# A change to a kernel

A Trainium2 kernel in raw Bass. Each change is traced through the code before it is run; then its result is given, and at the end why.

## The inputs

From the reference program:

~~~python
D_MODEL = 1024
BATCH = 1
SEQ = 2048
DEPTH = 1
CHUNK = 64
HEAD_DIM = 64
EPS = 1e-6
SWA_Q_HEADS = 8
SWA_KV_HEADS = 2
SWA_GROUP = SWA_Q_HEADS // SWA_KV_HEADS
WINDOW = 128
WINDOW_CHUNKS = WINDOW // CHUNK
SB_HEADS = 8
SB_BLOCK = 128
NUM_BUCKETS = 32
MAX_DISTANCE = 128
N_GROUPS = 4
EXPERTS_PER_GROUP = 8
N_EXPERTS = N_GROUPS * EXPERTS_PER_GROUP
TOP_K = 2
D_EXPERT = 512
ROW_BLOCK = 128
A_Q_WIDTH = SWA_Q_HEADS * HEAD_DIM
A_KV_WIDTH = SWA_KV_HEADS * HEAD_DIM
B_WIDTH = SB_HEADS * HEAD_DIM
N_BRANCH = 2
IN_WIDTHS = [A_Q_WIDTH, A_KV_WIDTH, A_KV_WIDTH, B_WIDTH, B_WIDTH, B_WIDTH, N_BRANCH * D_MODEL]
IN_WIDTH = sum(IN_WIDTHS)
IN_SPLITS = [int(v) for v in np.cumsum(IN_WIDTHS)[:-1]]
kernel_name = "hybrid_swa_stickbreak_hmoe_block"
_drawn_inputs = setup_inputs
def setup_inputs(seed: int = 0) -> dict:
    key = jax.random.key(seed)
    ks = jax.random.split(key, 20)
    f32 = jnp.float32
    nrm = lambda k, shape, scale: jax.random.normal(k, shape, f32) * scale
    return {
        "x": nrm(ks[0], (BATCH, SEQ, D_MODEL), 1.0),
        "norm_mix_g": 1.0 + nrm(ks[1], (DEPTH, D_MODEL), 0.02),
        "w_in": nrm(ks[2], (DEPTH, D_MODEL, IN_WIDTH), D_MODEL ** -0.5),
        "b_gate": nrm(ks[3], (DEPTH, N_BRANCH * D_MODEL), 0.02),
        "qa_norm_g": 1.0 + nrm(ks[4], (DEPTH, HEAD_DIM), 0.02),
        "ka_norm_g": 1.0 + nrm(ks[5], (DEPTH, HEAD_DIM), 0.02),
        "sinks": nrm(ks[6], (DEPTH, SWA_Q_HEADS), 0.5),
        "rel_bias_table": nrm(ks[7], (NUM_BUCKETS, SWA_Q_HEADS), 0.1),
        "w_proj_a": nrm(ks[8], (DEPTH, A_Q_WIDTH, D_MODEL), A_Q_WIDTH ** -0.5),
        "w_proj_b": nrm(ks[9], (DEPTH, B_WIDTH, D_MODEL), B_WIDTH ** -0.5),
        "w_out": nrm(ks[10], (DEPTH, D_MODEL, D_MODEL), D_MODEL ** -0.5),
        "norm_ffn_g": 1.0 + nrm(ks[11], (DEPTH, D_MODEL), 0.02),
        "w_group": nrm(ks[12], (DEPTH, D_MODEL, N_GROUPS), D_MODEL ** -0.5),
        "b_group": nrm(ks[13], (DEPTH, N_GROUPS), 0.01),
        "w_router": nrm(ks[14], (DEPTH, D_MODEL, N_EXPERTS), D_MODEL ** -0.5),
        "b_router": nrm(ks[15], (DEPTH, N_GROUPS, EXPERTS_PER_GROUP), 0.01),
        "w1": nrm(ks[16], (DEPTH, N_EXPERTS, D_MODEL, D_EXPERT), D_MODEL ** -0.5),
        "w3": nrm(ks[17], (DEPTH, N_EXPERTS, D_MODEL, D_EXPERT), D_MODEL ** -0.5),
        "w2": nrm(ks[18], (DEPTH, N_EXPERTS, D_EXPERT, D_MODEL), D_EXPERT ** -0.5),
    }
def setup_inputs(seed=0):
    import zlib
    import numpy as np
    out = dict(_drawn_inputs(seed))
    spreads = {}
    factors = {'b_gate': 5.142,
     'qa_norm_g': 8.0,
     'ka_norm_g': 7.195,
     'sinks': 8.0,
     'rel_bias_table': 3.117,
     'b_group': 14.067,
     'b_router': 4.218}
    for name, (base, spread) in spreads.items():
        noise = np.random.default_rng([zlib.crc32(name.encode()), seed]).standard_normal(out[name].shape)
        drawn = base * np.exp(spread * noise) if base else spread * noise
        out[name] = __import__('jax').numpy.asarray(drawn.astype(out[name].dtype))
    for name, factor in factors.items():
        out[name] = (out[name] * factor).astype(out[name].dtype)
    return out
~~~

## The kernel

This version passes the check below. Parts that the changes do not touch are left out, as marked.

~~~python
from contextlib import ExitStack
import numpy as np
import concourse.bass as bass
from concourse import mybir
F32 = mybir.dt.float32
F32R = mybir.dt.float32r
BF16 = mybir.dt.bfloat16
I32 = mybir.dt.int32
ACT = mybir.ActivationFunctionType
ALU = mybir.AluOpType
AX = mybir.AxisListType
P = 128
D = 1024
S = 2048
# ... lines 15 to 19 left out
HD = 64
# ... lines 21 to 23 left out
NG = 16
# ... lines 25 to 29 left out
F = 512
KF = F // P
MAXB = 2 * S // P + NE
TRASH = S
OUT_ROWS = S + P
# ... lines 35 to 39 left out
    def __init__(self, eng, sem, base=0):
        self.eng, self.sem, self.base, self.n = eng, sem, base, 0
# ... lines 42 to 45 left out
def norm_and_values(nc, x, g, ident_d, wv_d, hT_hi, hT_lo, vhl):
    with ExitStack() as c:
        sb = lambda n, s, d=F32: c.enter_context(nc.sbuf_tensor(n, s, d))
        used = []
        def sem(n):
            used.append(c.enter_context(nc.semaphore(n)))
            return used[-1]
# ... lines 53 to 56 left out
        g_bc = sb("nt_g", [P, D])
# ... lines 58 to 65 left out
        const_in = sem("nt_const_in")
# ... lines 67 to 76 left out
        def _(sp):
# ... lines 78 to 87 left out
            sp.dma_start(g_bc[:, :], g.partition_broadcast(P)).then_inc(const_in, 16)
            sp.dma_start(ident[:, :], ident_d).then_inc(const_in, 16)
# ... lines 90 to 110 left out
        def _(act):
# ... lines 112 to 123 left out
            def take_hi(n):
                act.wait_ge(transposed, n + 1)
                nc.scalar.copy(hT_hi[:, :, n * P:(n + 1) * P], pt[:, n % 2, :, :]).then_inc(hi_done, 1)
            def round_wv(q):
                act.wait_ge(wv_in[q % 2], (q // 2 + 1) * 16)
                nc.scalar.copy(wv_hi[:, 2 * q:2 * q + 2, :], wv[:, q % 2, :, :]).then_inc(wv_rounded, 1)
            def take_v(n):
# ... lines 131 to 133 left out
                nc.scalar.copy(vo[:, n % 2, :, 0, :], pv[:, n % 2, :, :]).then_inc(v_rounded, 1)
# ... lines 135 to 148 left out
        def _(dve):
            dve.wait_ge(const_in, 32)
            def normalise(n):
# ... lines 152 to 157 left out
                nc.vector.scalar_tensor_tensor(h[:, v, :], xt[:, n % NX, :], rstd[:, v:v + 1], g_bc[:, :],
                                               ALU.mult, ALU.mult).then_inc(h_ready, 1)
            def take_lo(n):
                dve.wait_ge(hi_done, n + 1)
                cols = slice(n * P, (n + 1) * P)
                nc.vector.tensor_tensor(hT_lo[:, :, cols], pt[:, n % 2, :, :], hT_hi[:, :, cols],
                                        ALU.subtract).then_inc(lo_done, 1)
            def split_wv(q):
                dve.wait_ge(wv_rounded, q + 1)
                nc.vector.tensor_tensor(wv_lo[:, 2 * q:2 * q + 2, :], wv[:, q % 2, :, :],
                                        wv_hi[:, 2 * q:2 * q + 2, :], ALU.subtract).then_inc(wv_split, 1)
            def split_v(n):
                dve.wait_ge(v_rounded, n + 1)
                nc.vector.tensor_tensor(vo[:, n % 2, :, 1, :], pv[:, n % 2, :, :], vo[:, n % 2, :, 0, :],
                                        ALU.subtract).then_inc(v_split, 1)
# ... lines 173 to 186 left out
        def _(pe):
            pe.wait_ge(const_in, 32)
# ... lines 189 to 195 left out
            def values(n):
# ... lines 197 to 199 left out
                rows = slice(n * P, (n + 1) * P)
                for k in range(KD):
                    if n == 0:
                        pe.wait_ge(wv_split, k // 2 + 1)
                    last = passes3(nc, pv[:, n % 2, :, :].rearrange("p h d -> p (h d)"), hT_hi[:, k, rows],
                                   hT_lo[:, k, rows], wv_hi[:, k, :], wv_lo[:, k, :], k == 0, k == KD - 1)
# ... lines 206 to 212 left out
def projection_and_banded_attention(nc, w_tiles, hT_hi, hT_lo, projF, qk_hi, qk_lo, hT_d, table, onehot, bias_z,
                                    g_q, g_k, sinks, ident_d, pair_ones, yaT, old_sems):
# ... lines 215 to 225 left out
    with ExitStack() as c:
        sb = lambda n, s, d=F32: c.enter_context(nc.sbuf_tensor(n, s, d))
        used = []
        def sem(n):
            used.append(c.enter_context(nc.semaphore(n)))
            return used[-1]
# ... lines 232 to 269 left out
        w_rounded, w_split = sem("ip_w_rounded"), sem("ip_w_split")
# ... lines 271 to 275 left out
        bias_in, const_in, prep = sem("ba_bias_in"), sem("ba_const_in"), sem("ba_prep")
# ... lines 277 to 292 left out
        def _(sp):
            def load_w(t):
                if t:
                    sp.wait_ge(w_split, t)
                sp.dma_start(w[:, :, :], w_tiles[t, :, :, :]).then_inc(w_in, 16)
# ... lines 298 to 306 left out
            def store_o(n):
                sp.wait_ge(o_ready, n + 1)
                sp.dma_start(yaT[:, :, n * P:(n + 1) * P].rearrange("t p s -> p t s"),
                             o[:, n % 2, :, :, :].rearrange("p t c s -> p t (c s)")).then_inc(o_stored[n % 2], 16)
            def unit(m):
                if m % NC_ == 2 and tile_of(m) + 2 < NTL:
                    load_w(tile_of(m) + 2)
                store_unit(m)
            load_w(0)
            for h2 in range(2):
                half = slice(h2 * CHUNK, (h2 + 1) * CHUNK)
                sp.dma_start(sink[half, 0, :], sinks[h2, :].partition_broadcast(CHUNK)).then_inc(const_in, 16)
                sp.dma_start(gq[half, :], g_q).then_inc(const_in, 16)
                sp.dma_start(gk[half, :], g_k).then_inc(const_in, 16)
            sp.dma_start(ident[:, :], ident_d).then_inc(const_in, 16)
            sp.dma_start(ones[:, :], pair_ones).then_inc(const_in, 16)
            load_w(1)
# ... lines 324 to 335 left out
        def _(pool):
# ... lines 337 to 347 left out
            for h2 in range(2):
                half = slice(h2 * CHUNK, (h2 + 1) * CHUNK)
                skew = bias_z.rearrange("(a b) z -> b a z", b=2)[h2][:, CHUNK - 1:CHUNK - 1 + CHUNK * NREL]
                pool.dma_start(bias[half, :, :], skew.rearrange("a (i r) -> i a r", r=NREL)[:, :, 0:P]) \
                    .then_inc(bias_in, 16)
            for b, src in enumerate((hT_hi, hT_lo)):
                for t in range(NC_):
                    pool.dma_start(hT_d[b, t, :, :, :], src[:, :, t * TC:(t + 1) * TC].bitcast(F32)).then_inc(kept, 16)
# ... lines 356 to 378 left out
        def _(act):
            nc.scalar.preload_act_table(ACT.Ln)
            def round_w(t):
                act.wait_ge(w_in, (t + 1) * 16)
                nc.scalar.copy(wh[:, t % 2, :, :], w[:, :, :]).then_inc(w_rounded, 1)
            def take(m):
# ... lines 385 to 387 left out
                dst = o_hi[:, m % 2, :]
                nc.scalar.copy(dst.bitcast(F32) if m < FIRST else dst, ps[:, m % 2, :]).then_inc(out_hi, 1)
                if m % NC_ == 1 and m >= NC_ and tile_of(m) + 1 < NTL:
                    round_w(tile_of(m) + 1)
# ... lines 392 to 410 left out
            def take_v(n):
# ... lines 412 to 414 left out
                nc.scalar.copy(vn[:, n % 2, :, :], ps_v).then_inc(vn_ready, 1)
# ... lines 416 to 421 left out
            def take_pT(n, cc):
# ... lines 423 to 425 left out
                nc.scalar.copy(pT[:, cc, :], ps_t[:, :]).then_inc(pT_ready, 1)
            round_w(0)
            round_w(1)
            for m in range(FIRST):
                take(m)
            act.wait_ge(const_in, 128)
# ... lines 432 to 456 left out
        def _(dve):
# ... lines 458 to 463 left out
            nc.vector.tensor_tensor(pair[NB:, :], tab[NB:, :], tab_hi[NB:, :], ALU.subtract).then_inc(tab_split, 1)
# ... lines 465 to 467 left out
            def split_w(t):
                dve.wait_ge(w_rounded, t + 1)
                nc.vector.tensor_tensor(wl[:, t % 2, :, :], w[:, :, :], wh[:, t % 2, :, :],
                                        ALU.subtract).then_inc(w_split, 1)
            def take_low(m):
                if m >= FIRST:
                    dve.wait_ge(out_hi, m + 1)
                    nc.vector.tensor_tensor(o_lo[:, m % 2, :], ps[:, m % 2, :], o_hi[:, m % 2, :],
                                            ALU.subtract).then_inc(out_lo, 1)
                if m % NC_ == 1 and m >= NC_ and tile_of(m) + 1 < NTL:
                    split_w(tile_of(m) + 1)
# ... lines 479 to 519 left out
            split_w(0)
            split_w(1)
            dve.wait_ge(const_in, 128)
# ... lines 523 to 548 left out
        def _(pe):
            def half_unit(m, h):
# ... lines 551 to 553 left out
                if h == 0:
                    pe.wait_ge(w_split, t + 1)
# ... lines 556 to 581 left out
            def scores(n):
# ... lines 583 to 585 left out
                for cc in range(2):
                    for pr in range(2):
                        for g in range(2):
                            rows = slice(g * HD, (g + 1) * HD)
                            last = nc.tensor.matmul(ps_s[:, g, cc, pr, :],
                                                    qn[rows, cc, 2 * pr:2 * pr + 2, :].rearrange("p t s -> p (t s)"),
                                                    kn[rows, cc * CHUNK:cc * CHUNK + P], start=True, stop=True)
# ... lines 593 to 616 left out
            pe.wait_ge(const_in, 128)
# ... lines 618 to 637 left out
def stick_breaking_and_gates(nc, qk_hi, qk_lo, vhl, hT_d, wg_tiles, b_gate, ident_d, neg_ident, mask_d, ybT, gates):
# ... lines 639 to 643 left out
    ENDS = [q for q, (_, g, ch) in enumerate(QUADS) if ch == NC_ - 1]
# ... lines 645 to 675 left out
    with ExitStack() as c:
        sb = lambda n, s, d=F32: c.enter_context(nc.sbuf_tensor(n, s, d))
        sem = lambda n: c.enter_context(nc.semaphore(n))
# ... lines 679 to 697 left out
        const_in, prep = sem("sb_const_in"), sem("sb_prep")
# ... lines 699 to 705 left out
        w_in, w_rounded, w_split = sem("sb_w_in"), sem("sb_w_rounded"), sem("sb_w_split")
# ... lines 707 to 713 left out
        def _(sp):
            def load_head(h):
                u, t = h % 2, h // 2
                half = slice(u * HD, (u + 1) * HD)
                for dst, rows, src, tile in (
                        (qs, 0, qk_hi, t), (qs, HD, qk_lo, t), (kh, 0, qk_hi, t + 4), (kh, HD, qk_hi, t + 4),
                        (kl, 0, qk_lo, t + 4), (kl, HD, qk_lo, t + 4)):
                    sp.dma_start(dst[rows:rows + HD, u, :].bitcast(F32), src[tile, half, :]).then_inc(head_in[u], 16)
            def load_v(h):
                sp.dma_start(v[:, h % 2, :, :].bitcast(F32), vhl[h, :, :, :]).then_inc(v_in[h % 2], 16)
            def load_w(n):
                sp.dma_start(w[:, :, :, :], wg_tiles[2 * n:2 * n + 2, :, :, :].rearrange("a p k c -> p a k c")) \
                    .then_inc(w_in, 16)
            def load_h(t, kp):
                for b, dst in enumerate((h_hi, h_lo)):
                    sp.dma_start(dst[:, 2 * kp:2 * kp + 2, :].bitcast(F32),
                                 hT_d[b, t, :, 2 * kp:2 * kp + 2, :]).then_inc(h_in[kp], 16)
            def store_y(n):
                h, g, _ = QUADS[ENDS[n]]
                sp.wait_ge(y_read, n + 1)
                sp.dma_start(ybT[h // 2, h % 2 * HD:(h % 2 + 1) * HD, g * TC:(g + 1) * TC],
                             y[:, n % 2, :]).then_inc(stored[n % 2], 16)
            def store_gate(it):
                p, t = divmod(it, NC_)
                for tt in range(2):
                    sp.wait_ge(g_read, 2 * it + 1 + tt)
                    sp.dma_start(gates[2 * p + tt, :, t * TC:(t + 1) * TC], go[:, tt, :]).then_inc(g_stored, 16)
            sp.dma_start(stage[:, 0, :], neg_ident).then_inc(const_in, 16)
            sp.dma_start(stage[:, 1, :], mask_d).then_inc(const_in, 16)
            sp.dma_start(ident[:, :], ident_d).then_inc(const_in, 16)
            load_head(0)
            load_w(0)
# ... lines 746 to 751 left out
            sp.wait_ge(w_split, 4)
            load_w(1)
            load_head(1)
            load_v(1)
            for j in range(NSTEP + 2):
                for it in range(NI):
                    if j == item_end(it) + 1:
                        store_gate(it)
                    for kp in range(KD // 2):
# ... lines 761 to 763 left out
                        if j == pair_end(it, kp) + 1 and it % NC_ == NC_ - 1 and kp == 3 and it // NC_ + 2 < NG // 2:
                            sp.wait_ge(w_split, (it // NC_ + 2) * 4)
                            load_w(it // NC_ + 2)
                for n, q in enumerate(ENDS):
# ... lines 768 to 780 left out
        def _(act):
# ... lines 782 to 789 left out
            def take_hi(j):
# ... lines 791 to 795 left out
                nc.scalar.copy(aT_hi[:, q % 2, b0:4, r * P:(r + 1) * P],
# ... lines 797 to 805 left out
            def round_w(kp):
                nc.scalar.copy(w_hi[:, :, 2 * kp:2 * kp + 2, :], w[:, :, 2 * kp:2 * kp + 2, :]).then_inc(w_rounded, 1)
            def take_y2(n):
# ... lines 809 to 811 left out
                nc.scalar.copy(y2[:, :], ps_y[HD:P, :]).then_inc(y2_done, 1)
            act.wait_ge(w_in, 16)
            for kp in range(KD // 2):
                round_w(kp)
            act.wait_ge(bias_in, 16)
            for j in range(NSTEP + 2):
# ... lines 818 to 824 left out
                for n, q in enumerate(ENDS):
                    if j == 4 * q + PROD + 1:
                        take_y2(n)
                for p in range(NG // 2 - 1):
                    for kp in range(KD // 2):
                        it = p * NC_ + NC_ - 1
                        if j == pair_end(it, kp) + 1:
                            act.wait_ge(w_in, (p + 2) * 16)
                            act.wait_ge(pair_done, 4 * it + kp + 1)
                            round_w(kp)
        @block.vector
        def _(dve):
            nc.vector.memset(zeros[:, :], 0.0)
            nc.vector.memset(R[:, :, :], 1.0).then_inc(prep, 1)
            dve.wait_ge(const_in, 48)
# ... lines 840 to 855 left out
            def take_lo(j):
# ... lines 857 to 860 left out
                nc.vector.tensor_tensor(aT_lo[part], ps_t[:, j % 2, b0 * P:TC].rearrange("p (b s) -> p b s", s=P),
                                        aT_hi[part], ALU.subtract).then_inc(lo_done, 1)
# ... lines 863 to 867 left out
            def split_w(kp):
                nc.vector.tensor_tensor(w_lo[:, :, 2 * kp:2 * kp + 2, :], w[:, :, 2 * kp:2 * kp + 2, :],
                                        w_hi[:, :, 2 * kp:2 * kp + 2, :], ALU.subtract).then_inc(w_split, 1)
            for kp in range(KD // 2):
                dve.wait_ge(w_rounded, kp + 1)
                split_w(kp)
            for j in range(NSTEP + 2):
# ... lines 875 to 878 left out
                for n, q in enumerate(ENDS):
                    if j == 4 * q + PROD + 1:
                        take_y(n)
                for p in range(NG // 2 - 1):
                    for kp in range(KD // 2):
                        if j == pair_end(p * NC_ + NC_ - 1, kp) + 1:
                            dve.wait_ge(w_rounded, p * 4 + kp + 5)
                            split_w(kp)
# ... lines 887 to 895 left out
        def _(pe):
# ... lines 897 to 936 left out
            def gate_group(m):
# ... lines 938 to 940 left out
                if m % 4 == 0:
                    pe.wait_ge(h_in[k // 2], (it + 1) * 32)
                    if it % NC_ == 0:
                        pe.wait_ge(w_split, it // NC_ * 4 + k // 2 + 1)
# ... lines 945 to 956 left out
                    product((j - PROD) // 4)
def merge_and_output_projection(nc, yaT, ybT, gates, wp_tiles, wo_d, x, g2, wr_d, ident_d, h2_d, out, logits):
    CT = 2 * P
    NCH = S // CT
    NO = D // P
# ... lines 962 to 972 stand in the diff
        wp_hi, wp_lo = sb("mo_wp_hi", [P, NO, KD, P], F32R), sb("mo_wp_lo", [P, NO, KD, P], F32R)
        wo_hi, wo_lo = sb("mo_wo_hi", [P, KD, D], F32R), sb("mo_wo_lo", [P, KD, D], F32R)
        m_hi, m_lo = sb("mo_m_hi", [P, 2, NO, CT], F32R), sb("mo_m_lo", [P, 2, NO, CT], F32R)
# ... lines 976 to 987 stand in the diff
        ps_t = c.enter_context(nc.psum_tensor("mo_ps_t", [P, KD, P], F32))
        ps_l = c.enter_context(nc.psum_tensor("mo_ps_l", [P, TC], F32))
# ... lines 990 to 997 stand in the diff
        sq_done, rms_ready, rstd_ready = sem("mo_sq_done"), sem("mo_rms_ready"), sem("mo_rstd_ready")
        h2_ready, turned, h2T_ready = sem("mo_h2_ready"), sem("mo_turned"), sem("mo_h2T_ready")
        l_done, l_read = sem("mo_l_done"), sem("mo_l_read")
        x1_stored, h2_stored = sem("mo_x1_stored"), sem("mo_h2_stored")
        block = c.enter_context(nc.Block())
# ... lines 1003 to 1052 stand in the diff
                    pool.wait_ge(x1_stored, n * 16)
                pool.dma_start(x1, x[here, :]).then_inc(x_in, 16)
                pool.wait_ge(x1_done, n + 1)
# ... lines 1056 to 1088 stand in the diff
                nc.scalar.activation(rms[:, :], ssq[:, :], ACT.Sqrt, scale=1.0 / D, bias=eps[:, :]).then_inc(rms_ready, 1)
            def take_h2T(n, hf):
                act.wait_ge(turned, 2 * n + hf + 1)
                if n:
                    act.wait_ge(l_done, n)
# ... lines 1094 to 1107 stand in the diff
                if ch + 1 < NCH:
                    round_y(ch + 1, 0)
                    round_y(ch + 1, 1)
                for v in range(2):
                    n = 2 * ch + v
                    if n:
                        take_h2T(n - 1, 0)
                        take_h2T(n - 1, 1)
                    norm(n)
                    if ch + 1 < NCH:
                        for u in range((ch + 1) * NO + 4 * v, (ch + 1) * NO + 4 * v + 4):
                            round_m(u)
            take_h2T(NT - 1, 0)
# ... lines 1121 to 1146 stand in the diff
                dve.wait_ge(x_in, (n + 1) * 16)
                nc.vector.tensor_tensor(x1, ps[:, :], x1, ALU.add).then_inc(x1_done, 1)
                dve.wait_ge(rms_ready, n + 1)
                nc.vector.reciprocal(rstd[:, :], rms[:, :]).then_inc(rstd_ready, 1)
                dve.wait_ge(rstd_ready, n + 1)
                nc.vector.scalar_tensor_tensor(h2, x1, rstd[:, :], g_bc[:, :], ALU.mult, ALU.mult).then_inc(h2_ready, 1)
            def take_logits(n):
# ... lines 1154 to 1170 stand in the diff
                    split_y(ch + 1, 0)
                    split_y(ch + 1, 1)
                for v in range(2):
                    n = 2 * ch + v
                    norm(n)
                    if ch + 1 < NCH:
                        first = (ch + 1) * NO + 4 * v
# ... lines 1178 to 1183 left out
                        split_m(first + 3)
                    elif n:
                        take_logits(n - 1)
            take_logits(NT - 1)
        @block.tensor
        def _(pe):
# ... lines 1190 to 1196 stand in the diff
                    pe.wait_ge(y_split, 2 * ch + br + 1)
                    for k in range(4):
                        kk = br * 4 + k
                        last = passes3(nc, ps_m[:, u % 3, br, :], wp_hi[:, n, kk, :], wp_lo[:, n, kk, :],
                                       y_hi[:, br, k, :], y_lo[:, br, k, :], k == 0, k == 3)
                last.then_inc(unit_done, 1)
            def half(n, hf):
                ch, part = n // 2, slice(n % 2 * P, (n % 2 + 1) * P)
                cols = slice(hf * TC, (hf + 1) * TC)
                if hf == 0 and n:
                    pe.wait_ge(x1_done, n)
                for k in range(KD):
# ... lines 1209 to 1215 stand in the diff
                    last.then_inc(mm_done, 1)
            def turn(n, hf):
                pe.wait_ge(h2_ready, n + 1)
                if n:
                    pe.wait_ge(h2T_ready, 2 * n + hf - 1)
                for k in range(hf * KD // 2, (hf + 1) * KD // 2):
                    last = nc.tensor.transpose(ps_t[:, k, :], rows[:, H2, k * P:(k + 1) * P], ident[:, :])
# ... lines 1223 to 1230 left out
            for u in range(NO):
                unit(u)
            pe.wait_ge(const_in, 48)
            for ch in range(NCH):
                for v in range(2):
# ... lines 1236 to 1242 left out
                    if ch + 1 < NCH:
                        unit((ch + 1) * NO + 4 * v)
                    if n:
                        route(n - 1)
                    if ch + 1 < NCH:
                        for u in range((ch + 1) * NO + 4 * v + 1, (ch + 1) * NO + 4 * v + 4):
# ... lines 1249 to 1254 left out
NPC = KD + KF
BT = MAXB + 3
def routing(nc, logits, bias_all, cst_d, w_pieces, idx_all, w_all, blk_tab, wr, w_in):
    with ExitStack() as c:
        sb = lambda n, s, d=F32: c.enter_context(nc.sbuf_tensor(n, s, d))
        sem = lambda n: c.enter_context(nc.semaphore(n))
# ... lines 1261 to 1281 left out
        hi, lo = sb("rt_hi", [P, 32]), sb("rt_lo", [P, 32])
# ... lines 1283 to 1289 left out
        const_in, step = sem("rt_const_in"), sem("rt_step")
# ... lines 1291 to 1297 left out
        def _(sp):
            sp.dma_start(cst[:, :], cst_d).then_inc(const_in, 16)
            sp.dma_start(b_bc[:, :], bias_all.partition_broadcast(P)).then_inc(const_in, 16)
# ... lines 1301 to 1309 left out
        def _(pe):
            pe.wait_ge(const_in, 32)
# ... lines 1312 to 1322 left out
        def _(dve):
            V = nc.vector
            ch = Chain(dve, step)
            dve.wait_ge(const_in, 32)
# ... lines 1327 to 1329 left out
            def first_max(out1h, src, m, key, kmax, rev, width):
                ch(V.tensor_reduce(m, src, AX.X, ALU.max))
                ch(V.tensor_tensor(key, src, bc(m.unsqueeze(2), [P, NT, width]), ALU.is_equal))
# ... lines 1333 to 1336 left out
            V.tensor_tensor(gs[:, :, :], G, bc(gm[:, :].unsqueeze(2), [P, NT, GR]), ALU.subtract).then_inc(exp_in, 1)
# ... lines 1338 to 1343 left out
            V.tensor_tensor(ed[:, :], mx[1][:, :], mx[0][:, :], ALU.subtract).then_inc(exp_in, 1)
# ... lines 1345 to 1367 left out
            ch(V.tensor_tensor(off[:, :], ends[:, :], nblk[:, :], ALU.subtract))
# ... lines 1369 to 1376 left out
            ch(V.tensor_copy(hi[:, :], hi_i[:, :]))
            ch(V.tensor_copy(lo[:, :], lo_i[:, :]))
            for a in range(32):
# ... lines 1380 to 1383 left out
                V.tensor_scalar(row1h[:, v, :], iota, lo[:, a:a + 1], None, ALU.is_equal)
                V.tensor_scalar(blk1h[:, v, 0, :], iota[:, 0:64], hi[:, a:a + 1], None, ALU.is_equal)
                V.tensor_scalar(blk1h[:, v, 1, :], iota[:, 0:64], hi[:, a:a + 1],
                                cst[:, C_TOK + t:C_TOK + t + 1], ALU.is_equal, ALU.mult)
                V.tensor_scalar(blk1h[:, v, 2, :], iota[:, 0:64], hi[:, a:a + 1], w[:, k, t:t + 1],
                                ALU.is_equal, ALU.mult).then_inc(hot_ready, 1)
            ch(V.tensor_tensor(blk_tab[:, 0:NE], ends[0:1, :], nblk[0:1, :], ALU.subtract))
# ... lines 1391 to 1395 left out
            ch(V.tensor_tensor(tmp[:, :], tab[:, 1, :], tmp[:, :], ALU.subtract))
# ... lines 1397 to 1401 left out
def experts(nc, h2_d, w_pieces, ident_d, idx_all, w_all, blk_tab, wr, w_in, out):
    with ExitStack() as c:
        sb = lambda n, s, d=F32: c.enter_context(nc.sbuf_tensor(n, s, d))
        sem = lambda n: c.enter_context(nc.semaphore(n))
        HF, HK, QP = F // 2, KF // 2, KD // 2
        wu_hi, wu_lo = sb("ex_wu_hi", [P, KD, D], F32R), sb("ex_wu_lo", [P, KD, D], F32R)
        wd_hi, wd_lo = sb("ex_wd_hi", [P, 2, KF, D], F32R), sb("ex_wd_lo", [P, 2, KF, D], F32R)
# ... lines 1409 to 1411 left out
        g_hi, g_lo = sb("ex_g_hi", [P, KF, P], F32R), sb("ex_g_lo", [P, KF, P], F32R)
# ... lines 1413 to 1420 left out
        const_in = sem("ex_const_in")
# ... lines 1422 to 1436 left out
        def all_experts(eng, up_weights, down_weights, rows):
            def one(e, u, more=True):
                first, end = bounds(eng, e)
                with eng.Fori(first, end) as b:
                    rows(b, first, e, u, more)
                if more:
                    up_weights(e + 1, end)
            up_weights(0, 0)
            down_weights(0, 0)
# ... lines 1446 to 1449 left out
            one(NE - 1, 1, more=False)
# ... lines 1451 to 1453 left out
        def _(sp):
            sp.dma_start(ident[:, :], ident_d).then_inc(const_in, 16)
# ... lines 1456 to 1458 left out
            def up(e):
                for j in range(KD):
                    sp.wait_ge(up_split, e * KD + (j + 1))
                    load(e + 1, j)
            up(0)
            sp.wait_ge(down_split, KF)
            for k in range(KF):
                load(1, KD + k)
            with sp.Fori(0, NE - 2) as e:
                end = sp.value_load(blk_tab[0:1, bass.ds(e + NE, 1)], min_val=1, max_val=MAXB)
                sp.wait_ge(down_split, end * KF + KF)
                for k in range(KF):
                    load(e + 2, KD + k)
                up(e + 1)
        @block.gpsimd
        def _(pool):
            nc.gpsimd.sem_inc(y_free, 1)
            def fetch(b):
# ... lines 1477 to 1479 left out
                nc.gpsimd.indirect_dma_start(xg[:, :], None, h2_d,
# ... lines 1481 to 1504 left out
        def _(act):
            nc.scalar.preload_act_table(ACT.Silu)
            def round_x(b):
                act.wait_ge(x_turned, b + 1)
                nc.scalar.copy(x_hi[:, :, :], ps_x[:, :, :]).then_inc(x_rounded, 1)
            def up_weights(e, first):
                for j in range(KD):
# ... lines 1512 to 1519 stand in the diff
                    nc.scalar.copy(wd_hi[:, u, k, :], wr[:, KD + k, :]).then_inc(down_rounded, 1)
            def rows(b, first, e, u, more):
                def silu(h):
                    act.wait_ge(up_used, b * KD + (KD + QP * (h + 1)))
                    nc.scalar.activation(s[:, h, :], ps_h[:, h, 0, :], ACT.Silu).then_inc(s_ready, 1)
                def round_g(h):
                    act.wait_ge(g_turned, b * 2 + (h + 1))
                    nc.scalar.copy(g_hi[:, h * HK:(h + 1) * HK, :].rearrange("p k r -> p (k r)"),
                                   ps_g[:, h, 0:HF]).then_inc(g_rounded, 1)
# ... lines 1529 to 1539 stand in the diff
                act.wait_ge(y_free, b + 1)
                nc.scalar.activation(y[:, :], ps_y[:, :], ACT.Copy, scale=w_rows[:, :]).then_inc(y_read, 1)
            round_x(0)
            act.wait_ge(y_clear, 1)
            all_experts(act, up_weights, down_weights, rows)
            take_y(total(act))
        @block.vector
        def _(dve):
            nc.vector.memset(ps_y[:, :], 0.0).then_inc(y_clear, 1)
            def split_x(b):
                dve.wait_ge(x_rounded, b + 1)
                nc.vector.tensor_tensor(x_lo[:, :, :], ps_x[:, :, :], x_hi[:, :, :], ALU.subtract).then_inc(x_split, 1)
            def up_weights(e, first):
                for j in range(KD):
                    dve.wait_ge(up_rounded, e * KD + (j + 1))
                    nc.vector.tensor_tensor(wu_lo[:, j, :], wr[:, j, :], wu_hi[:, j, :],
                                            ALU.subtract).then_inc(up_split, 1)
            def down_piece(n, u, k):
                dve.wait_ge(down_rounded, n * KF + (k + 1))
                nc.vector.tensor_tensor(wd_lo[:, u, k, :], wr[:, KD + k, :], wd_hi[:, u, k, :],
                                        ALU.subtract).then_inc(down_split, 1)
            def down_weights(e, u):
                for k in range(KF):
                    down_piece(0, u, k)
            def rows(b, first, e, u, more):
                def gate(h):
                    dve.wait_ge(s_ready, b * 2 + (h + 1))
                    nc.vector.tensor_tensor(g[:, h, :], ps_h[:, h, 1, :], s[:, h, :], ALU.mult).then_inc(g_ready, 1)
                def split_g(h):
                    dve.wait_ge(g_rounded, b * 2 + (h + 1))
                    part = slice(h * HK, (h + 1) * HK)
                    nc.vector.tensor_tensor(g_lo[:, part, :].rearrange("p k r -> p (k r)"), ps_g[:, h, 0:HF],
                                            g_hi[:, part, :].rearrange("p k r -> p (k r)"),
                                            ALU.subtract).then_inc(g_split, 1)
                gate(0)
# ... lines 1575 to 1586 stand in the diff
            all_experts(dve, up_weights, down_weights, rows)
        @block.tensor
        def _(pe):
            nc.tensor.sem_inc(up_used, KD)
            nc.tensor.sem_inc(block_done, 1)
            pe.wait_ge(const_in, 16)
            def turn_x(b):
                pe.wait_ge(x_in, b * 16 + 16)
                for k in range(KD):
# ... lines 1596 to 1603 stand in the diff
                            cols = slice((k % 2) * F, (k % 2 + 1) * F)
                            last = passes3(nc, ps_h[:, h, :, :].rearrange("p a c -> p (a c)"), x_hi[:, k, :],
                                           x_lo[:, k, :], wu_hi[:, j, cols], wu_lo[:, j, cols], k == 0, k == KD - 1)
                        last.then_inc(up_used, 1)
                def turn_g(h):
                    pe.wait_ge(g_ready, b * 2 + (h + 1))
                    for k in range(HK):
                        last = nc.tensor.transpose(ps_g[:, h, k * P:(k + 1) * P], g[:, h, k * P:(k + 1) * P], ident[:, :])
                    last.then_inc(g_turned, 1)
                def down(k):
                    pe.wait_ge(down_split, first * KF + (k + 1))
                    for m in range(2):
                        cols = slice(m * TC, (m + 1) * TC)
                        last = passes3(nc, ps_y[:, cols], g_hi[:, k, :], g_lo[:, k, :], wd_hi[:, u, k, cols],
                                       wd_lo[:, u, k, cols], k == 0, k == KF - 1)
# ... lines 1619 to 1632 stand in the diff
                down(3)
            turn_x(0)
            all_experts(pe, lambda e, first: None, lambda e, u: None, rows)
def build(nc, x, g1, w_in, w_vb, w_gate, b_gate, g_q, g_k, sinks, table, wp, wo, g2, wr, b_all, w_exp,
          ident, pair_ones, neg_ident, mask, onehot, cst, out):
    with ExitStack() as c:
        dram = lambda n, s: nc.dram_tensor(n, s, F32, kind="Internal").ap()
        projF = dram("projF", [NF, P, SPAD])
        qk_hi, qk_lo = dram("qk_hi", [NQK, P, S]), dram("qk_lo", [NQK, P, S])
        gates = dram("gates", [NG, P, S])
        hT_d, vhl = dram("hT_d", [2, NC_, P, KD, TC]), dram("vhl", [HB, P, NT, P])
        bias_z = dram("band_bias", [8, CHUNK * (CHUNK + P)])
        yaT, ybT = dram("yaT", [4, P, S]), dram("ybT", [4, P, S])
        h2 = dram("h2", [OUT_ROWS, D])
        with nc.sbuf_tensor("hT_hi", [P, KD, S], F32R) as hT_hi, nc.sbuf_tensor("hT_lo", [P, KD, S], F32R) as hT_lo:
            nt_sems = norm_and_values(nc, x, g1, ident, w_vb, hT_hi, hT_lo, vhl)
            projection_and_banded_attention(nc, w_in, hT_hi, hT_lo, projF, qk_hi, qk_lo, hT_d, table, onehot, bias_z,
                                            g_q, g_k, sinks, ident, pair_ones, yaT, nt_sems)
        stick_breaking_and_gates(nc, qk_hi, qk_lo, vhl, hT_d, w_gate, b_gate, ident, neg_ident, mask, ybT, gates)
        sb = lambda n, s, d: c.enter_context(nc.sbuf_tensor(n, s, d))
        logits = sb("logits", [P, NT, GR + NE], F32)
        merge_and_output_projection(nc, yaT, ybT, gates, wp, wo, x, g2, wr, ident, h2, out, logits)
# ... lines 1655 to 1657 left out
        w_in = [c.enter_context(nc.semaphore(f"ex_w_in{j}")) for j in range(NPC)]
        routing(nc, logits, b_all, cst, w_exp, idx_all, w_all, blk_tab, w_raw, w_in)
        experts(nc, h2, w_exp, ident, idx_all, w_all, blk_tab, w_raw, w_in, out)
def constants():
# ... lines 1662 to 1672 left out
    cst[:, C_TRASH] = TRASH + p
# ... lines 1674 to 1686 left out
def kernel(**inputs):
# ... lines 1688 to 1697 left out
    wp = np.concatenate([wa, a["w_proj_b"][0]], axis=0)
    rows = lambda w: w.reshape(KD, P, -1).transpose(1, 0, 2)
# ... lines 1700 to 1702 left out
    w_exp = np.concatenate([w13, a["w2"][0].reshape(NE, KF, P, D)], axis=1).reshape(NE * (KD + KF), P, D)
    arrays = {
# ... lines 1705 to 1707 left out
        "w_vb": rows(w_in[:, b0 + 1024:b0 + 1536]),
# ... lines 1709 to 1714 left out
        "wp": tiles(wp),
        "wo": rows(a["w_out"][0]),
        "g2": a["norm_ffn_g"][0],
        "wr": rows(np.concatenate([a["w_group"][0], a["w_router"][0]], axis=1)),
# ... lines 1719 to 1726 left out
    aps["out"] = nc.dram_tensor("out_x", (OUT_ROWS, D), F32, kind="ExternalOutput").ap()
# ... lines 1728 to 1730 left out
~~~

## The check

Each version is built for the chip and then run in the instruction-level simulator with its race detector on. The run must end, and the outputs must be finite and agree with the reference within bounds. A version can fail by a data race, a semaphore race, a deadlock, NaN or inf, wrong values, a read of memory that it has not written, or a refusal by the build. The simulator fills memory that was never written with NaN and refuses most reads of bytes that still belong to an earlier tile.

## Change 1, to the kernel above

~~~diff
--- before.py
+++ after.py
@@ -962,11 +962,11 @@
     NR = GR + NE
     NW = NO + KD
     NS = 3
-    X1, H2, H2T = 0, 1, 2
-    pieces = [(0, 0), (0, 1)]
-    for n in range(NO):
-        pieces += [(0, n + 2)] * (n + 2 < NO) + [(1, n)]
-    turn_of = {piece: i for i, piece in enumerate(pieces)}
+    X1, H2, H2T = 1, 2, 0
+    NGS = 3
+    READ = [2 + n * 5 // 4 for n in range(NO + 1)]
+    def piece(wp, wo, i):
+        return wp[:, i, :, :].rearrange("p k c -> p (k c)") if i < NO else wo[:, i - NO, :]
     with ExitStack() as c:
         sb = lambda n, s, d=F32: c.enter_context(nc.sbuf_tensor(n, s, d))
         sem = lambda n: c.enter_context(nc.semaphore(n))
@@ -976,12 +976,13 @@
         y_hi, y_lo = sb("mo_y_hi", [P, 2, 4, CT], F32R), sb("mo_y_lo", [P, 2, 4, CT], F32R)
         rows = sb("mo_rows", [P, NS, D])
         y = sb("mo_y", [P, 4, CT])
-        ga = sb("mo_gates", [P, 2, 2, CT])
+        ga = sb("mo_gates", [P, NGS, 2, CT])
         g_bc, ident = sb("mo_g", [P, D]), sb("mo_ident", [P, P])
         wr = sb("mo_wr", [P, KD, NR])
         eps, ssq = sb("mo_eps", [P, 1]), sb("mo_ssq", [P, 1])
         rms, rstd = sb("mo_rms", [P, 1]), sb("mo_rstd", [P, 1])
         x1, h2 = rows[:, X1, :], rows[:, H2, :]
+        y_first = g_bc[:, :].rearrange("p (t s) -> p t s", t=4)
         h2T = rows[:, H2T, :].rearrange("p (k r) -> p k r", k=KD)
         ps_m = c.enter_context(nc.psum_tensor("mo_ps_m", [P, 3, 2, CT], F32))
         ps = c.enter_context(nc.psum_tensor("mo_ps", [P, D], F32))
@@ -990,8 +991,8 @@
         const_in, prep = sem("mo_const_in"), sem("mo_prep")
         w_in = [sem(f"mo_w_in{v}") for v in range(NS)]
         w_rounded, w_split = sem("mo_w_rounded"), sem("mo_w_split")
-        y_in, y_rounded, y_split = sem("mo_y_in"), sem("mo_y_rounded"), sem("mo_y_split")
-        g_in = [sem("mo_g_in0"), sem("mo_g_in1")]
+        y_in, y_first_in, y_rounded, y_split = sem("mo_y_in"), sem("mo_y_first_in"), sem("mo_y_rounded"), sem("mo_y_split")
+        g_in = [sem(f"mo_g_in{v}") for v in range(NGS)]
         unit_done, weighted, m_ready = sem("mo_unit_done"), sem("mo_weighted"), sem("mo_m_ready")
         m_rounded, m_split = sem("mo_m_rounded"), sem("mo_m_split")
         x_in, mm_done, x1_done = sem("mo_x_in"), sem("mo_mm_done"), sem("mo_x1_done")
@@ -1003,50 +1004,55 @@
         @block.sync
         def _(sp):
             def load_w(i):
-                m, n = pieces[i]
                 if i >= NS:
                     sp.wait_ge(w_split, i - NS + 1)
-                src = wo_d[:, n, :] if m else wp_tiles[n, :, :, :].rearrange("p k c -> p (k c)")
+                src = wo_d[:, i - NO, :] if i >= NO else wp_tiles[i, :, :, :].rearrange("p k c -> p (k c)")
                 sp.dma_start(rows[:, i % NS, :], src).then_inc(w_in[i % NS], 16)
             def load_y(ch, br):
-                if ch or br:
-                    sp.wait_ge(y_split, 2 * ch + br)
-                src = (yaT, ybT)[br]
-                sp.dma_start(y[:, :, :], src[:, :, ch * CT:(ch + 1) * CT].rearrange("t p s -> p t s")).then_inc(y_in, 16)
+                if ch:
+                    sp.wait_ge(y_split, 1 if (ch, br) == (1, 0) else 2 * ch + br)
+                src, dst = (yaT, ybT)[br], y_first if (ch, br) == (0, 1) else y[:, :, :]
+                sp.dma_start(dst, src[:, :, ch * CT:(ch + 1) * CT].rearrange("t p s -> p t s")) \
+                    .then_inc(y_first_in if (ch, br) == (0, 1) else y_in, 16)
             def load_gates(u):
                 ch, n = divmod(u, NO)
-                if u >= 2:
-                    sp.wait_ge(m_split, u - 1)
-                sp.dma_start(ga[:, u % 2, :, :], gates[n::NO, :, ch * CT:(ch + 1) * CT].rearrange("b p s -> p b s")) \
-                    .then_inc(g_in[u % 2], 16)
+                if u >= NGS:
+                    sp.wait_ge(m_split, u - NGS + 1)
+                sp.dma_start(ga[:, u % NGS, :, :], gates[n::NO, :, ch * CT:(ch + 1) * CT].rearrange("b p s -> p b s")) \
+                    .then_inc(g_in[u % NGS], 16)
             load_y(0, 0)
             load_w(0)
+            load_y(0, 1)
             load_w(1)
-            load_y(0, 1)
             load_gates(0)
+            load_w(2)
             load_gates(1)
-            load_w(2)
-            sp.dma_start(g_bc[:, :], g2.partition_broadcast(P)).then_inc(const_in, 16)
+            load_gates(2)
             sp.dma_start(ident[:, :], ident_d).then_inc(const_in, 16)
             sp.dma_start(wr[:, :, :], wr_d).then_inc(const_in, 16)
-            load_w(3)
-            load_y(1, 0)
-            for n in range(2, NO):
-                load_w(2 * n)
-                load_gates(n)
-                load_w(2 * n + 1)
-            load_gates(NO)
-            load_gates(NO + 1)
+            u = NGS
+            for i in range(NS, NW):
+                if u <= NO and i >= 2 + READ[u - 1]:
+                    load_gates(u)
+                    u += 1
+                load_w(i)
+                if i == NS:
+                    load_y(1, 0)
+                if i == NS + 1:
+                    sp.wait_ge(y_split, 2)
+                    sp.dma_start(g_bc[:, :], g2.partition_broadcast(P)).then_inc(const_in, 16)
+            for u in range(u, NO + NGS):
+                load_gates(u)
             for ch in range(1, NCH):
                 load_y(ch, 1)
                 if ch + 1 < NCH:
                     load_y(ch + 1, 0)
-                for u in range(ch * NO + 2, min((ch + 1) * NO + 2, NCH * NO)):
+                for u in range(ch * NO + NGS, min((ch + 1) * NO + NGS, NCH * NO)):
                     load_gates(u)
         @block.gpsimd
         def _(pool):
             nc.gpsimd.memset(eps[:, :], EPS).then_inc(prep, 1)
-            pool.wait_ge(w_split, NW)
+            pool.wait_ge(w_split, NW - 2)
             for n in range(NT):
                 here = slice(n * P, (n + 1) * P)
                 if n:
@@ -1056,33 +1062,36 @@
                 pool.dma_start(out[here, :], x1).then_inc(x1_stored, 16)
                 pool.wait_ge(h2_ready, n + 1)
                 pool.dma_start(h2_d[here, :], h2).then_inc(h2_stored, 16)
-            pool.dma_start(out[TRASH:OUT_ROWS, :], h2).then_inc(h2_stored, 16)
-            pool.dma_start(h2_d[TRASH:OUT_ROWS, :], h2).then_inc(h2_stored, 16)
+                if n == 0:
+                    pool.dma_start(out[TRASH:OUT_ROWS, :], h2).then_inc(h2_stored, 16)
+                    pool.dma_start(h2_d[TRASH:OUT_ROWS, :], h2).then_inc(h2_stored, 16)
             pool.wait_ge(x1_stored, NT * 16)
             pool.wait_ge(h2_stored, NT * 16 + 32)
         @block.scalar
         def _(act):
             nc.scalar.preload_act_table(ACT.Sqrt)
-            def round_w(m, n):
-                i = turn_of[m, n]
+            def round_w(i):
                 act.wait_ge(w_in[i % NS], (i // NS + 1) * 16)
-                dst = wo_hi[:, n, :] if m else wp_hi[:, n, :, :].rearrange("p k c -> p (k c)")
-                nc.scalar.copy(dst, rows[:, i % NS, :]).then_inc(w_rounded, 1)
+                nc.scalar.copy(piece(wp_hi, wo_hi, i), rows[:, i % NS, :]).then_inc(w_rounded, 1)
             def round_y(ch, br):
-                act.wait_ge(y_in, (2 * ch + br + 1) * 16)
+                if (ch, br) == (0, 1):
+                    act.wait_ge(y_first_in, 16)
+                else:
+                    act.wait_ge(y_in, max(2 * ch + br, 1) * 16)
                 if ch:
                     act.wait_ge(unit_done, ch * NO)
-                nc.scalar.copy(y_hi[:, br, :, :], y[:, :, :]).then_inc(y_rounded, 1)
+                src = y_first if (ch, br) == (0, 1) else y[:, :, :]
+                nc.scalar.copy(y_hi[:, br, :, :], src).then_inc(y_rounded, 1)
             def round_m(u):
                 ch, n = divmod(u, NO)
                 act.wait_ge(m_ready, u + 1)
                 if ch >= 2:
                     act.wait_ge(mm_done, 2 * (ch - 1))
-                nc.scalar.copy(m_hi[:, ch % 2, n, :], ga[:, u % 2, 0, :]).then_inc(m_rounded, 1)
+                nc.scalar.copy(m_hi[:, ch % 2, n, :], ga[:, u % NGS, 0, :]).then_inc(m_rounded, 1)
             def norm(n):
                 act.wait_ge(x1_done, n + 1)
                 if n:
-                    act.wait_ge(h2_stored, n * 16)
+                    act.wait_ge(h2_stored, n * 16 + 32)
                     act.wait_ge(turned, 2 * n)
                 nc.scalar.activation(h2, x1, ACT.Square, accum_out=ssq[:, :]).then_inc(sq_done, 1)
                 act.wait_ge(sq_done, n + 1)
@@ -1094,14 +1103,15 @@
                 part = slice(hf * KD // 2, (hf + 1) * KD // 2)
                 nc.scalar.copy(h2T[:, part, :], ps_t[:, part, :]).then_inc(h2T_ready, 1)
             round_y(0, 0)
-            round_w(0, 0)
+            round_w(0)
             round_y(0, 1)
-            round_w(0, 1)
+            round_w(1)
             for n in range(NO):
-                if n + 2 < NO:
-                    round_w(0, n + 2)
+                for i in range(READ[n], READ[n + 1]):
+                    round_w(i)
                 round_m(n)
-                round_w(1, n)
+            for i in range(READ[NO], NW):
+                round_w(i)
             act.wait_ge(prep, 1)
             act.wait_ge(w_split, NW)
             for ch in range(NCH):
@@ -1121,26 +1131,25 @@
             take_h2T(NT - 1, 1)
         @block.vector
         def _(dve):
-            def split_w(m, n):
-                i = turn_of[m, n]
+            def split_w(i):
                 dve.wait_ge(w_rounded, i + 1)
-                hi = wo_hi[:, n, :] if m else wp_hi[:, n, :, :].rearrange("p k c -> p (k c)")
-                lo = wo_lo[:, n, :] if m else wp_lo[:, n, :, :].rearrange("p k c -> p (k c)")
-                nc.vector.tensor_tensor(lo, rows[:, i % NS, :], hi, ALU.subtract).then_inc(w_split, 1)
+                nc.vector.tensor_tensor(piece(wp_lo, wo_lo, i), rows[:, i % NS, :], piece(wp_hi, wo_hi, i),
+                                        ALU.subtract).then_inc(w_split, 1)
             def split_y(ch, br):
                 dve.wait_ge(y_rounded, 2 * ch + br + 1)
-                nc.vector.tensor_tensor(y_lo[:, br, :, :], y[:, :, :], y_hi[:, br, :, :], ALU.subtract).then_inc(y_split, 1)
+                src = y_first if (ch, br) == (0, 1) else y[:, :, :]
+                nc.vector.tensor_tensor(y_lo[:, br, :, :], src, y_hi[:, br, :, :], ALU.subtract).then_inc(y_split, 1)
             def weigh(u):
-                v = u % 2
+                v = u % NGS
                 dve.wait_ge(unit_done, u + 1)
-                dve.wait_ge(g_in[v], (u // 2 + 1) * 16)
+                dve.wait_ge(g_in[v], (u // NGS + 1) * 16)
                 nc.vector.tensor_tensor(ga[:, v, :, :], ps_m[:, u % 3, :, :], ga[:, v, :, :], ALU.mult).then_inc(weighted, 1)
                 dve.wait_ge(weighted, u + 1)
                 nc.vector.tensor_tensor(ga[:, v, 0, :], ga[:, v, 0, :], ga[:, v, 1, :], ALU.add).then_inc(m_ready, 1)
             def split_m(u):
                 ch, n = divmod(u, NO)
                 dve.wait_ge(m_rounded, u + 1)
-                nc.vector.tensor_tensor(m_lo[:, ch % 2, n, :], ga[:, u % 2, 0, :], m_hi[:, ch % 2, n, :],
+                nc.vector.tensor_tensor(m_lo[:, ch % 2, n, :], ga[:, u % NGS, 0, :], m_hi[:, ch % 2, n, :],
                                         ALU.subtract).then_inc(m_split, 1)
             def norm(n):
                 dve.wait_ge(mm_done, n + 1)
@@ -1154,17 +1163,18 @@
                 dve.wait_ge(l_done, n + 1)
                 nc.vector.tensor_copy(logits[:, n, :], ps_l[:, 0:NR]).then_inc(l_read, 1)
             split_y(0, 0)
-            split_w(0, 0)
+            split_w(0)
             split_y(0, 1)
-            split_w(0, 1)
+            split_w(1)
             for n in range(NO):
-                if n + 2 < NO:
-                    split_w(0, n + 2)
+                for i in range(READ[n], READ[n + 1]):
+                    split_w(i)
                 weigh(n)
                 if n:
                     split_m(n - 1)
-                split_w(1, n)
             split_m(NO - 1)
+            for i in range(READ[NO], NW):
+                split_w(i)
             dve.wait_ge(const_in, 48)
             for ch in range(NCH):
                 if ch + 1 < NCH:
@@ -1190,7 +1200,7 @@
             def unit(u):
                 ch, n = divmod(u, NO)
                 if ch == 0:
-                    pe.wait_ge(w_split, turn_of[0, n] + 1)
+                    pe.wait_ge(w_split, n + 1)
                 if u >= 3:
                     pe.wait_ge(weighted, u - 2)
                 for br in range(2):
@@ -1209,7 +1219,7 @@
                     if hf == 0 and n % 2 == 0:
                         pe.wait_ge(m_split, ch * NO + k + 1)
                     if hf == 0 and n == 0:
-                        pe.wait_ge(w_split, turn_of[1, k] + 1)
+                        pe.wait_ge(w_split, NO + k + 1)
                     last = passes3(nc, ps[:, cols], m_hi[:, ch % 2, k, part], m_lo[:, ch % 2, k, part],
                                    wo_hi[:, k, cols], wo_lo[:, k, cols], k == 0, k == KD - 1)
                 if hf:
@@ -1512,8 +1522,8 @@
                     act.wait_ge(w_in[j], e * 16 + 16)
                     act.wait_ge(up_used, first * KD + (j + 1))
                     nc.scalar.copy(wu_hi[:, j, :], wr[:, j, :]).then_inc(up_rounded, 1)
-            def down_weights(e, u, b=None):
-                for k in range(KF):
+            def down_weights(e, u, b=None, lo=0, hi=KF):
+                for k in range(lo, hi):
                     act.wait_ge(w_in[KD + k], e * 16 + 16)
                     if b is not None:
                         act.wait_ge(down_split, b * KF + (k + 1))
@@ -1529,11 +1539,15 @@
                 silu(0)
                 take_y(b)
                 if more:
-                    down_weights(e + 1, 1 - u, b)
+                    down_weights(e + 1, 1 - u, b, 0, 2)
+                round_g(0)
+                if more:
+                    down_weights(e + 1, 1 - u, b, 2, 3)
                 silu(1)
-                round_g(0)
                 round_x(b + 1)
                 round_g(1)
+                if more:
+                    down_weights(e + 1, 1 - u, b, 3, 4)
             def take_y(b):
                 act.wait_ge(block_done, b + 1)
                 act.wait_ge(ix_y_ready, b * 2 + 2)
@@ -1575,12 +1589,12 @@
                 if more:
                     down_piece(b + 1, 1 - u, 0)
                     down_piece(b + 1, 1 - u, 1)
-                gate(1)
                 split_g(0)
                 if more:
                     down_piece(b + 1, 1 - u, 2)
+                gate(1)
+                split_x(b + 1)
                 split_g(1)
-                split_x(b + 1)
                 if more:
                     down_piece(b + 1, 1 - u, 3)
             split_x(0)
@@ -1596,8 +1610,8 @@
                     last = nc.tensor.transpose(ps_x[:, k, :], xg[:, k * P:(k + 1) * P], ident[:, :])
                 last.then_inc(x_turned, 1)
             def rows(b, first, e, u, more):
-                def up(h):
-                    for q in range(QP):
+                def up(h, lo, hi):
+                    for q in range(lo, hi):
                         j = h * QP + q
                         pe.wait_ge(up_split, e * KD + (j + 1))
                         for k in (2 * q, 2 * q + 1):
@@ -1619,14 +1633,15 @@
                     if k == KF - 1:
                         last.then_inc(block_done, 1)
                 pe.wait_ge(x_split, b + 1)
-                up(0)
-                up(1)
+                up(0, 0, QP)
+                up(1, 0, QP // 2)
                 turn_g(0)
+                up(1, QP // 2, QP)
                 turn_x(b + 1)
+                turn_g(1)
                 pe.wait_ge(g_split, b * 2 + 1)
                 pe.wait_ge(y_read, b + 1)
                 down(0)
-                turn_g(1)
                 down(1)
                 pe.wait_ge(g_split, b * 2 + 2)
                 down(2)
~~~

### Trace

1. The hunks in order.
- Merge header: x1, h2, h2T move to `rows` slots 1, 2, 0; `NGS = 3`; `READ` replaces `pieces`.
- Buffers: `ga` gets 3 slots; `y_first` is a view of `g_bc`; semaphores `mo_y_first_in` and a third `mo_g_in`.
- SP: new order of weight, y and gate loads; `g_bc` is loaded after `y_split` 2.
- Pool: `w_split` threshold becomes NW-2; trash stores move to n == 0.
- ACT, DVE: rounding and splitting follow `READ`; the `h2_stored` wait gains 32.
- PE: `w_split` thresholds n+1 and NO+k+1.
- Experts: ACT, DVE and PE orders inside `rows` change, and `up(1)` is cut in two.

2. Space. Does the larger `ga` fit? Bytes per partition: wp 65536, wo 65536, m 32768, y_hi/lo 16384, rows 12288, y 4096, ga 3·2·256·4 = 6144, g_bc 4096, ident 512, wr 8·36·4 = 1152, four scalars 16 (128 if padded to 32 bytes each), logits 16·36·4 = 2304. The sum is 210832, or 210944 padded. The Trainium skill's SBUF page gives about 208 KiB usable, 212992. About 2 KiB remains, so it fits. PSUM shapes do not change.

3. `READ` = [2,3,4,5,7,8,9,10,12]. ACT rounds 0, 1, then 2 / 3 / 4 / 5,6 / 7 / 8 / 9 / 10,11 before round_m(0..7), then 12..15. DVE splits in the same order. Every piece 0..15 occurs once, ascending, so `w_rounded >= i + 1` and `w_split >= n + 1` name the right piece. weigh(n) needs unit n, hence wp piece n; READ[n+1] is at least n+3, so that piece is split first. wo piece k is index 8+k, matching `NO + k + 1`.

4. Can SP deadlock? load_w(i) waits for `w_split` i-2. load_gates(u) for u>=3 waits for `m_split` u-2, that is split_m(u-3), issued after weigh(u-2), which needs pieces below READ[u-1].
The condition `i >= 2 + READ[u - 1]` places gates 3 at i=6, 4 at 7, 5 at 9, 6 at 10, 7 at 11, 8 at 12, so those pieces are already issued. In the other direction, split of piece i-3 needs weigh(n) for READ[n+1] <= i-3: n=3 first matters at i=10, n=4 at 11, n=5 at 12, n=6 at 13, n=7 at 15. All those gates are issued earlier. Gates 9 and 10 then need `m_split` 7 and 8, which DVE reaches before pieces 12..15. No cycle.

5. Steady gates. For ch=1, u runs 11..18; gates 18 needs `m_split` 16, split_m(15), which DVE's ch=0 iteration ends with (`split_m(first + 3)`, first = 12). load_y(2,1) follows and is needed only in the ch=1 iteration. Last trip: ch=7 runs 59..63. Slot u%3 is rewritten only after split_m(u-3), itself after round_m and weigh; each slot has its own semaphore with target (u//3+1)·16. One more slot only loosens the hidden DVE order.

6. y loads. `y_in` receives (0,0)→16, (1,0)→32, (1,1)→48; ACT waits max(2ch+br,1)·16, giving 16, 32, 48. load_y(1,0) waits for `y_split` 1, the last reader of (0,0); load_y(1,1) for 3. (0,1) uses `y_first_in` alone.
Does the `g_bc` load overwrite y_first early? `sp.wait_ge(y_split, 2)` stands before it, and split_y(0,1) follows its rounding through `y_rounded`. DVE's norm reads g_bc only after `const_in` 48, which needs all three constant DMAs. y_first is 4·256 floats, exactly g_bc. Closed.

7. Rows reuse. Is 14 enough for Pool? Slot 1 last holds piece 13 (13%3 = 1); `w_split` 14 means it is rounded and split, and piece 16 does not exist. Piece 14 is in slot 2 and 15 in slot 0, untouched by x1. ACT writes h2 and h2T only after `act.wait_ge(w_split, NW)`. That closes it.

8. Trash stores. At n=0 three DMAs read h2: total 48. ACT norm(1) waits 16+32 = 48 before overwriting h2; norm(2) waits 64, the total after n=1. The final wait is 16·16+32. The rows stored are finite h2 of tile 0, with the same shape as before. Each threshold is the full total issued, so no partial count can satisfy it.

9. Experts, dependency walk for block b.
PE: up(0), up(1) q=0,1, turn_g(0), up(1) q=2,3, turn_x(b+1), turn_g(1), down 0..3.
ACT: silu(0), take_y, pieces 0,1, round_g(0), piece 2, silu(1), round_x, round_g(1), piece 3.
DVE: gate(0), pieces 0,1, split_g(0), piece 2, gate(1), split_x, split_g(1), piece 3.
turn_g(0) needs gate(0), which needs silu(0) at `up_used` 8b+12, after up(0). round_g(0) needs only turn_g(0). silu(1) needs 8b+16 from the second half of up(1), which PE reaches without ACT's later work. gate(1) needs silu(1); turn_g(1) needs gate(1), which precedes split_x on DVE. round_x needs turn_x, which PE issues before turn_g(1). round_g(1) and split_g(1) follow. No engine waits on something behind itself. Pool's fetch lines are left out; the order of take_y and turn_x relative to up is unchanged.

10. Does cutting up(1) break accumulation? ps_h[:,1] is one 2 KiB bank; turn_g(0) writes ps_g. The PSUM page confines a first-matmul clear to its own bank, so the open group survives. k still runs 0..7 with start at 0 and stop at 7.

11. Overwrites. x_hi and x_lo of b+1 are written after `x_turned`, which follows every up read on PE. ps_x is rewritten after `x_split` b+1. g_hi part 0 is written earlier now, but after take_y(b), whose `block_done` b+1 ends block b-1's down reads. turn_g(1) of block b writes ps_g half 1 while round_g(0) and split_g(0) use half 0; `ps_g[:, h, 0:HF]` suggests separate banks, and the allocation line is left out. Even so, turn_g(1) follows gate(1), issued behind split_g(0) on DVE, so those reads are earlier. ps_h half 1 is rewritten after gate(1) of b-1, via `g_ready`.

12. Down pieces. ACT order 0,1,2,3 keeps `down_rounded` counts; rewriting wd_hi[1-u,k] waits for `down_split` 4b+k+1, exactly the previous block's split of piece k. PE reads the other half u. Delaying piece 3 blocks nothing in block b.

13. Weighing: no fault was met. The riskiest new access is the x1 DMA into `rows` slot 1 before all splits finish, closed by `pool.wait_ge(w_split, NW - 2)` together with 13%3 = 1. Residual risk is the 2 KiB SBUF margin and the hidden Pool lines. The forecast is a pass.

Verdict before the run: it passes the check (chance of passing: 88 in 100).

### Result

The version passed the check. It also gave the right result on a Trainium2 chip.

## Why change 1 passed

A near version failed with a semaphore race:

~~~text
SemaphoreRace: Activation (I-16000) waits for semaphore $197 mo_y_in >= 16, which can be met by SP (I-15705) (incremented it to 16) and also by SP (I-15707) (incremented it to 32): on hardware the wait may pass after either.
~~~

From that version to this one:

~~~diff
--- before.py
+++ after.py
@@ -992,5 +992,5 @@
         w_in = [sem(f"mo_w_in{v}") for v in range(NS)]
         w_rounded, w_split = sem("mo_w_rounded"), sem("mo_w_split")
-        y_in, y_rounded, y_split = sem("mo_y_in"), sem("mo_y_rounded"), sem("mo_y_split")
+        y_in, y_first_in, y_rounded, y_split = sem("mo_y_in"), sem("mo_y_first_in"), sem("mo_y_rounded"), sem("mo_y_split")
         g_in = [sem(f"mo_g_in{v}") for v in range(NGS)]
         unit_done, weighted, m_ready = sem("mo_unit_done"), sem("mo_weighted"), sem("mo_m_ready")
@@ -1013,5 +1013,6 @@
                     sp.wait_ge(y_split, 1 if (ch, br) == (1, 0) else 2 * ch + br)
                 src, dst = (yaT, ybT)[br], y_first if (ch, br) == (0, 1) else y[:, :, :]
-                sp.dma_start(dst, src[:, :, ch * CT:(ch + 1) * CT].rearrange("t p s -> p t s")).then_inc(y_in, 16)
+                sp.dma_start(dst, src[:, :, ch * CT:(ch + 1) * CT].rearrange("t p s -> p t s")) \
+                    .then_inc(y_first_in if (ch, br) == (0, 1) else y_in, 16)
             def load_gates(u):
                 ch, n = divmod(u, NO)
@@ -1074,5 +1075,8 @@
                 nc.scalar.copy(piece(wp_hi, wo_hi, i), rows[:, i % NS, :]).then_inc(w_rounded, 1)
             def round_y(ch, br):
-                act.wait_ge(y_in, (2 * ch + br + 1) * 16)
+                if (ch, br) == (0, 1):
+                    act.wait_ge(y_first_in, 16)
+                else:
+                    act.wait_ge(y_in, max(2 * ch + br, 1) * 16)
                 if ch:
                     act.wait_ge(unit_done, ch * NO)
~~~

The easiest place to break was the first pair of y loads. `load_y` now waits only `if ch:`, so `load_y(0, 0)` and `load_y(0, 1)` are issued with no wait between them. Their destinations differ, `y` and `y_first`, so the data do not collide; only the completion count could.

In the near version both loads did `.then_inc(y_in, 16)`. The message says Activation's wait for `mo_y_in >= 16` can be met by either SP increment, to 16 or to 32. ACT could then copy `y` before its own load had landed. The deciding rule is in the message and in the Trainium skill's DMA page: two DMAs in flight must not share one semaphore when a wait asks for less than their total, since the later one's engine completions can fill the count.

Here `(0, 1)` increments `y_first_in`, and `round_y` waits for that alone. On `y_in`, the next load, `(1, 0)`, waits for `y_split` 1, which follows ACT's pass of 16; its target is `max(2, 1) * 16 = 32`, and `(1, 1)` waits for `y_split` 3 and targets 48. Before the change, `load_y(0, 1)` waited for `y_split` 1, so one semaphore sufficed. `y_first` shares bytes with `g_bc`, whose load stands behind `sp.wait_ge(y_split, 2)`. The near version on a chip: not run.

The trace in hindsight. The forecast was right. Step 6 decided it: it gave `(0, 1)` its own semaphore, recounted `y_in` as 16, 32, 48, and closed the `g_bc` alias with `y_split` 2. It did not say that one shared semaphore would race, which the near run shows. Recounted: the space sum 210832, the `READ` list, gates 3 to 8 at i = 6, 7, 9, 10, 11, 12, and the `h2_stored` total of 48. Step 9 left Pool's fetch lines unseen and step 11 the `ps_g` allocation; the passes settle that the build accepts the space and that neither left-out part brought a failure in these runs.

To carry over. When a change drops the wait between two DMA loads so that both are in flight, check that each has its own semaphore or that every wait asks for the full total issued (as `h2_stored` does with 48), and that every later increment on a shared one is ordered after the earlier wait or after the increments which that wait counted.
